# A change to a kernel

A Trainium2 kernel in raw Bass. Each change is traced through the code before it is run; then its result is given, and at the end why.

## The inputs

From the reference program:

~~~python
D_MODEL = 1024
BATCH = 1
SEQ = 512
DEPTH = 2
N_MIXERS = 2
N_CONV = (DEPTH + 1) // 2
N_ATTN = DEPTH // 2
CONV_WIDTH = 31
N_HEADS = 8
HEAD_DIM = D_MODEL // (2 * N_HEADS)
V_DIM = 2 * HEAD_DIM
Q_BLOCK = 128
NUM_BUCKETS = 32
MAX_EXACT = NUM_BUCKETS // 2
MAX_DISTANCE = 128
D_FF = int(math.ceil(8 * D_MODEL / 3 / 256) * 256)
PLE_DIM = 256
EPS = 1e-6
CHUNK = 64
A_HEADS = 8
A_HEAD_DIM = 64
A_WIDTH = A_HEADS * A_HEAD_DIM
IDX_HEADS = 8
IDX_DIM = 64
TOPK_MAX = 256
B_WIDTH = 512
B_GROUPS = 8
SHORT_CONV = 3
C_WIDTH = 512
POOL_WINDOWS = (2, 4, 8, 16)
C_GROUPS = len(POOL_WINDOWS)
C_GROUP_DIM = C_WIDTH // C_GROUPS
D_HEADS = 8
D_NOPE = 64
D_ROPE = 32
D_V = 64
Q_LORA = 384
KV_LORA = 256
ROPE_BASE = 10000.0
D_FF_2 = 2816
FFN_CONV = 3
LN_EPS = 1e-5
RMS_EPS = 1e-6
DN_ALPHA = (2 * DEPTH) ** 0.25
DN_BETA = (8 * DEPTH) ** -0.25
NEG = -1e30
EVEN_IN = sum(EVEN_SIZES)
EVEN_OUT = A_WIDTH + B_WIDTH
ODD_SIZES = (C_WIDTH, Q_LORA, KV_LORA, D_ROPE)
N_ODD = DEPTH // 2
def setup_inputs(seed=0):
    out = dict(first_inputs(seed))
    for name, value in second_inputs(seed + 1).items():
        if name != "x":
            out[name + "_2"] = value
    return out
def setup_inputs(seed=0):
    import zlib
    import numpy as np
    out = dict(_drawn_inputs(seed))
    spreads = {}
    factors = {'attn_lambda_k2': 2.992,
     'ple_norm_g': 3.713,
     'ada_b_2': 3.18,
     'ln_mix_g_2': 3.728,
     'ln_mix_b_2': 3.979,
     'ln_ffn_g_2': 3.982,
     'ln_ffn_b_2': 4.013,
     'q_norm_g_2': 8.0,
     'w_uq_2': 4.317,
     'kv_norm_g_2': 8.0}
    for name, (base, spread) in spreads.items():
        noise = np.random.default_rng([zlib.crc32(name.encode()), seed]).standard_normal(out[name].shape)
        drawn = base * np.exp(spread * noise) if base else spread * noise
        out[name] = __import__('jax').numpy.asarray(drawn.astype(out[name].dtype))
    for name, factor in factors.items():
        out[name] = (out[name] * factor).astype(out[name].dtype)
    return out
~~~

## The kernel

This version passes the check below. Parts that the changes do not touch are left out, as marked.

~~~python
import math
from contextlib import ExitStack
import concourse.bass as bass
import numpy as np
from concourse import mybir
F32 = mybir.dt.float32
F32R = mybir.dt.float32r
ALU = mybir.AluOpType
ACT = mybir.ActivationFunctionType
AX = mybir.AxisListType
P = 128
S = 512
D = 1024
DC = D // P
# ... lines 15 to 17 left out
HC = FC // 2
# ... lines 19 to 31 left out
QK_DIM = NOPE + ROPE
# ... lines 33 to 35 left out
BANKS = 4
# ... lines 37 to 45 left out
PARAM_AT, _n = {}, 0
for _name, _w in PARAM_WIDTHS:
    PARAM_AT[_name] = _n
    _n += _w
N_PARAMS = _n
# ... lines 51 to 67 left out
    stages, loads, tiles_after, split_no, width = {}, [], [], [], []
# ... lines 69 to 71 left out
        stages[name] = (len(loads), slots, tiles)
# ... lines 73 to 117 left out
class Step:
    def __init__(self, first, counter=None, unroll=0):
        self.first, self.counter, self.unroll = first, counter, unroll
    def at(self, f):
        if self.counter is None:
            return f(self.first)
        return f(self.first) + self.counter * (f(self.first + self.unroll) - f(self.first))
def run_steps(engine, n, body, unroll=4, peel=0, tail=0):
# ... lines 126 to 138 left out
        self.seen = {}
    def next(self, sem, n=1):
        self.seen[sem.name] = self.seen.get(sem.name, 0) + n
        return self.seen[sem.name]
    def take(self, sem, n):
        return self.next(sem, n) - n
class Chain:
    def __init__(self, engine, sem):
        self.engine, self.sem = engine, sem
        self.base = self.local = 0
        self.per, self.step_base = 0, 0
    def begin(self, per):
        self.base += self.local
        self.local, self.per = 0, per
    def step(self, st):
        assert self.local in (0, self.per), self.local
        self.local = 0
        self.step_base = st.at(lambda j: j * self.per)
    def end(self, n):
        assert self.local == self.per, self.local
        self.base += n * self.per
        self.local = self.step_base = 0
    def __call__(self, instruction, open_=0):
# ... lines 162 to 164 left out
def build(nc, a, out):
    stages, landed_due, tiles_after, split_no, slot_width, hi_free = plan_slots()
    n_slots = len(slot_width)
    with ExitStack() as ctx:
# ... lines 169 to 173 left out
        def sb(name, width, dt=F32):
            return region(width, (name, 0, width, dt))
        def sem(name):
            return ctx.enter_context(nc.semaphore(name))
        pairs = [region(SLOT, (f"weight_raw{s}", 0, SLOT, F32), (f"weight_lo{s}", 0, SLOT, F32R)) for s in range(RING)]
        raw, w_lo = [r for r, _ in pairs], [l for _, l in pairs]
        w_hi = [sb(f"weight_hi{s}", SLOT, F32R) for s in range(HI_RING)]
        h = sb("h", DC * S)
        u_hi, u_lo = sb("u_hi", DC * S, F32R), sb("u_lo", DC * S, F32R)
        act, act_hi, act_lo = region(FC * S, ("act", 0, FC * S, F32), ("act_hi", 0, HC * S, F32R),
                                     ("act_lo", HC * S, HC * S, F32R))
        arena = sb("arena", 8192)
        tmp = sb("tmp", 8 * S)
        par = sb("par", N_PARAMS)
        con = sb("con", N_CONSTS)
        p_sb, p_lo, p_hi = region(4 * S, ("p_sb", 0, 4 * S, F32), ("p_lo", 0, 2 * S, F32R), ("p_hi", 2 * S, 2 * S, F32R))
# ... lines 190 to 195 stand in the diff
            return t[:, c * S:(c + n) * S]
        def pcol(name, i=0):
            at = PARAM_AT[name] + i
            return par[:, at:at + 1]
        def pcol_at(name, st, f):
            if st.counter is None:
                return pcol(name, f(st.first))
            return par[:, bass.ds(st.at(lambda j: PARAM_AT[name] + f(j)), 1)]
        def chunk_at(t, st, f):
            if st.counter is None:
# ... lines 206 to 210 left out
        ident, flip, ones, ones64 = const("ident"), const("flip"), const("ones"), const("ones64")
        key_fold, chunkmask, ahead = const("key_fold"), const("chunkmask"), const("ahead")
        eps_rms, eps_ln = con[:, CONST_AT["eps"]:CONST_AT["eps"] + 1], con[:, CONST_AT["eps"] + 1:CONST_AT["eps"] + 2]
        sq = [chunk(tmp, 0), chunk(tmp, 1)]
        sum1, sum2 = chunk(tmp, 2), chunk(tmp, 3)
        rinv = [chunk(tmp, 4), chunk(tmp, 5)]
        act_tmp = [chunk(tmp, 6), chunk(tmp, 7)]
# ... lines 218 to 220 left out
        conv_out = arena[:, 0:DC * S]
# ... lines 222 to 258 left out
        def tap_diag(c, t):
            at = pe_base[c] + t
            src, at = (diag_early, at) if c < 5 else (diag_late, at - early_taps)
# ... lines 262 to 294 left out
        tile_used = sem("tile_used")
        h_ready = sem("h_ready")
        squared = sem("squared")
# ... lines 298 to 303 stand in the diff
        lat_ready = sem("lat_ready")
        key_turned = sem("key_turned")
# ... lines 306 to 308 left out
        rinv_done = sem("rinv_done")
        t_ready = sem("t_ready")
        hi_done = sem("hi_done")
        x_ready = sem("x_ready")
# ... lines 313 to 315 left out
        h_out = sem("h_out")
# ... lines 317 to 323 left out
        xn_ready = sem("xn_ready")
# ... lines 325 to 369 left out
        def _(sp):
# ... lines 371 to 377 left out
            def load(name, sources, unroll=4, only=None):
                k0, slots, _ = stages[name]
                def body(st):
                    s = (k0 + st.first) % RING
                    if k0 + st.first >= RING:
                        sp.wait_ge(tile_done, st.at(lambda j: tiles_after[k0 + j - RING]))
                    for dst, src in sources(st, raw[s]):
                        sp.dma_start(dst, src).then_inc(landed[s], 16)
# ... lines 386 to 399 left out
                def f(st, slot):
                    return [
                        (k_by(slot[:, 0:DC * P], DC, P), columns(wa, st, lambda j: at_a + j * P, P)),
                        (k_by(slot[:, DC * P:], kb, P), columns(wb, st, lambda j: at_b + j * P, P)),
                    ]
# ... lines 405 to 468 left out
            sp.wait_ge(tile_done, stages["e_out"][2] + 1)
# ... lines 470 to 482 left out
        def _(pe):
# ... lines 484 to 515 left out
                def body(st):
                    w = slot_of(name, st)
                    for i in range(2):
                        bank = open_tile(t0, st, 2, i)
                        for k in range(kc[i]):
                            mm = product(bank, cols(w, i, k), x[i](k), k == 0, k == kc[i] - 1)
                        mm.then_inc(tile_done, 1)
                    if behind:
                        behind(st.first)
# ... lines 525 to 552 left out
            def stage_down(name):
                t0 = stages[name][2]
                x0 = n.take(x_ready, HC)
                def body(st):
                    w = slot_of(name, st)
                    bank = open_tile(t0, st, 1, 0)
                    for k in range(HC):
                        if k in (0, HC - 1):
                            pe.wait_ge(x_ready, x0 + (HC - 1 if k == 0 else HC))
                        mm = product(bank, halves(w, lambda t: t[:, k * P:(k + 1) * P]),
                                     (chunk(act_hi, k), chunk(act_lo, k)), k == 0, k == HC - 1)
                    mm.then_inc(tile_done, 1)
                run_steps(pe, DC, body, 4)
            def rms_stat(adds=9):
# ... lines 567 to 577 stand in the diff
                for q in range(4):
                    mm = pe.matmul(ps[q * TURN:(q + 1) * TURN, 6, 0:48], const("fold"), rows[:, :, q], start=True, stop=True)
# ... lines 580 to 582 left out
                def body(st):
                    w = slot_of(name, st)
                    for i in range(2):
                        bank = open_tile(t0, st, 2, i)
                        for b in range(2):
                            for k in range(DC):
                                mm = product(bank[:, b * 256:(b + 1) * 256],
                                             halves(xu(k), lambda t: t[:, tok(2 * i + b)]),
                                             halves(w, lambda t: t[:, k * 256:(k + 1) * 256]), k == 0, k == DC - 1)
                        mm.then_inc(tile_done, 1)
                run_steps(pe, stages[name][1], body, 4)
            def attention(kind, behind_first=None):
# ... lines 595 to 598 left out
                    pe.wait_ge(tile_used, stages["e_out"][2] + BANKS)
                def score_tiles(g):
                    nonlocal item
                    for comp in range(C):
                        for b in range(NB):
# ... lines 604 to 612 left out
                            else:
                                seen = nk - 64
# ... lines 615 to 656 left out
            def qkv_attention():
                G = HEADS
                first = stages["qk0"][2]
                x0 = n.take(x_ready, DC)
                l0, s0, q0 = n.take(ln_done, G), n.take(scaled, 4 * G), n.take(squared, G)
# ... lines 662 to 780 left out
            pe.matmul(ps[:, 5, 0:2], ones[0:64, :], lam[0:64, 0:2], start=True, stop=True).then_inc(lam_mm, 1)
            rms_stat()
            def pe_taps(c):
# ... lines 784 to 788 left out
                for t in range(PE_TAPS[c]):
                    mm = pe.matmul(ps[:, 4 + c % 2], tap_diag(c, t), conv_in[c % 3][:, t:t + S], start=t == 0, stop=t == PE_TAPS[c] - 1)
# ... lines 791 to 797 stand in the diff
                    stage_gemm(f"up{i}{part}", wait=part == "a", stat=rms_stat if part == "a" else None)
                    stage_down(f"down{i}{part}")
# ... lines 800 to 837 left out
            pe.wait_ge(relu_done, n.seen["relu_done"])
            pe.wait_ge(tables_landed, 16)
            pe.wait_ge(rows_landed, 32 * HEADS)
# ... lines 841 to 851 stand in the diff
                    pe.matmul(ps[:, 4 if i < 3 else 5], ones, sq[i % 2], start=i in (0, 3), stop=i in (2, 4)).then_inc(stat_done, 1)
            def behind_input(j):
# ... lines 854 to 883 left out
            def pool_products():
# ... lines 885 to 889 left out
                    pe.matmul(bank, w[:, g * P:(g + 1) * P], pool_in[g][:, 16:], start=True, stop=True).then_inc(tile_done, 1)
                pe.wait_ge(tile_used, stages["o_out"][2] + BANKS)
# ... lines 892 to 902 stand in the diff
            link = Chain(dve, d_chain)
            ada_link = Chain(dve, ada_chain)
            items = [0]
            def read_tile(st, f):
                dve.wait_ge(tile_done, st.at(lambda j: f(j) + 1))
                return ps[:, f(st.first) % BANKS]
            def one_tile(t):
                return read_tile(Step(0), lambda _: t)
            def sums_begin(ln):
# ... lines 912 to 918 stand in the diff
                    dve.wait_ge(summed, st.at(lambda j: s0 + 2 + 2 * j))
                    dve.tensor_tensor(sum1, sum1, src, ALU.add).then_inc(summed, 1)
                dve.wait_ge(squared, st.at(lambda j: q0 + j + 1))
                if not ln:
                    dve.wait_ge(summed, st.at(lambda j: s0 + 1 + j))
                dve.tensor_tensor(sum2, sum2, sq[st.first % 2], ALU.add).then_inc(summed, 1)
            def low(t, hi, lo, count):
                dve.wait_ge(hi_done, count)
                dve.tensor_tensor(lo, t, hi.bitcast(F32), ALU.subtract).then_inc(x_ready, 1)
            def low_u(c, count, t=None):
                low(sq[c % 2] if t is None else t, chunk(u_hi, c), chunk(u_lo, c), count)
            def rms_apply(gain, gain_at):
                i0, x0 = n.take(hi_done, DC), n.take(x_ready, DC)
                n.take(t_ready, DC)
                dve.wait_ge(rinv_done, n.next(rinv_done))
                for c in range(DC + 1):
                    if c < DC:
                        if c >= 2 or x0:
                            dve.wait_ge(x_ready, x0 + max(c - 1, 0))
                        dve.scalar_tensor_tensor(sq[c % 2], chunk(h, c), pcol(gain, gain_at + c), rinv[0],
# ... lines 939 to 974 stand in the diff
                        g = mod[:, gate + st.first:gate + st.first + 1] if st.counter is None else \
                            mod[:, bass.ds(st.at(lambda j: gate + j), 1)]
                        if first:
                            t = act_tmp[st.first % 2]
                            link(dve.tensor_scalar(t, bank, g, None, ALU.mult))
                            dve.scalar_tensor_tensor(hc, hc, DN_ALPHA, t, ALU.mult, ALU.add).then_inc(tile_used, 1)
                        else:
                            dve.scalar_tensor_tensor(hc, bank, g, hc, ALU.mult, ALU.add).then_inc(tile_used, 1)
                        if sums:
                            dve.wait_ge(tile_used, st.at(lambda j: BANKS + t0 + j + 1))
                    elif bias is not None:
                        dve.scalar_tensor_tensor(hc, bank, pcol_at(bias, st, lambda j: j), hc,
                                                 ALU.add, ALU.add).then_inc(tile_used, 1)
                    elif scaled:
                        t = act_tmp[st.first % 2]
                        link(dve.tensor_tensor(t, bank, rinv[0], ALU.mult))
# ... lines 991 to 998 stand in the diff
                    i0, _ = n.take(hi_done, DC), n.take(x_ready, DC)
                    for c in range(DC):
                        dve.wait_ge(hi_done, i0 + c + 1)
                        dve.scalar_tensor_tensor(chunk(u_lo, c), chunk(h, c), pcol(gain[0], gain[1] + c), chunk(u_hi, c).bitcast(F32),
                                                 ALU.mult, ALU.subtract).then_inc(x_ready, 1)
                    sums_add(Step(DC - 1), base, chunk(h, DC - 1), ln)
                elif between:
# ... lines 1006 to 1014 stand in the diff
                acc = ada_acc
                for kk in range(2):
# ... lines 1017 to 1020 left out
                    else:
                        ada_link(dve.scalar_tensor_tensor(acc, ada_slot[kk], by, acc, ALU.mult, ALU.add))
                    dve.sem_inc(ada_used, 1)
                if s == 3:
# ... lines 1025 to 1031 left out
                    dve.tensor_reduce(rows, ada_turned.rearrange("p (b n) -> p b n", n=TURN), AX.X, ALU.add).then_inc(ada_fold, 1)
            def up_stage(i, part):
                t0 = stages[f"up{i}{part}"][2]
                a0, y0, i0, x0 = [n.take(s_, HC) for s_ in (act_done, t_ready, hi_done, x_ready)]
# ... lines 1036 to 1039 left out
                def body(st):
                    ada_link.step(st)
                    bank = read_tile(st, lambda j: t0 + 2 * j)
                    dve.tensor_tensor(act_tmp[st.first % 2], bank, rinv[0], ALU.mult).then_inc(gate_scaled, 1)
                    ada_step(i, st, jj)
                    bank = read_tile(st, lambda j: t0 + 2 * j + 1)
                    dve.wait_ge(act_done, st.at(lambda j: a0 + j + 1))
                    t = sq[st.first % 2]
                    dve.wait_ge(x_ready, st.at(lambda j: x0 + j))
                    dve.tensor_tensor(t, act_tmp[st.first % 2], bank, ALU.mult).then_inc(t_ready, 1)
                    dve.wait_ge(t_ready, st.at(lambda j: y0 + j + 1))
                    dve.sem_inc(tile_used, 2)
                    low(t, chunk_at(act_hi, st, lambda j: j), chunk_at(act_lo, st, lambda j: j), st.at(lambda j: i0 + j + 1))
# ... lines 1053 to 1058 left out
            def up_conv_stage(i, layer, part):
                t0 = stages[f"up{i}{part}"][2]
                a0, i0, x0 = n.take(act_done, 3 * HC), n.take(hi_done, HC), n.take(x_ready, HC)
# ... lines 1062 to 1083 left out
            def ple_stage(i, sums):
# ... lines 1085 to 1087 left out
                if sums:
                    base = sums_begin(False)
                link.begin(1)
                def body(st):
                    link.step(st)
                    bank = read_tile(st, lambda j: t0 + 2 * j)
                    dve.tensor_tensor(act_tmp[st.first % 2], bank, rinv[0], ALU.mult).then_inc(gate_scaled, 1)
                    if sums and st.first:
                        sums_add(Step(st.first - 1), base, chunk(h, st.first - 1), False)
                    bank = read_tile(st, lambda j: t0 + 2 * j + 1)
                    dve.wait_ge(act_done, st.at(lambda j: a0 + j + 1))
                    t = act_tmp[st.first % 2]
                    link(dve.tensor_tensor(t, t, bank, ALU.mult))
                    hc = chunk_at(h, st, lambda j: j)
                    dve.tensor_tensor(hc, hc, t, ALU.add).then_inc(tile_used, 2)
# ... lines 1103 to 1118 left out
            def qkv_attention():
# ... lines 1120 to 1122 left out
                i0 = n.take(hi_done, G)
# ... lines 1124 to 1128 left out
                r0, s0 = n.take(rinv_done, G), n.take(scaled, 4 * G)
# ... lines 1130 to 1205 left out
            def attention(kind, beside=None):
# ... lines 1207 to 1209 left out
                o0, s0 = n.take(o_done, G), n.take(scaled, 4 * G)
                n.take(squared, G if norm else 0)
                i0, x0 = [n.take(s_, G if norm else G // 2) for s_ in (hi_done, x_ready)]
# ... lines 1213 to 1292 left out
            base = sums_begin(False)
# ... lines 1294 to 1305 left out
            base = sums_begin(True)
# ... lines 1307 to 1317 left out
            def conv_taps(c):
# ... lines 1319 to 1337 left out
                if c == 0:
                    dve.wait_ge(pe_taps_done, 1)
                    link(dve.tensor_tensor(y, ps[:, 4], y, ALU.add))
                    dve.wait_ge(side_added, side_adds[1])
                    link(dve.tensor_tensor(y, y, side_acc[0], ALU.add))
                    dve.sem_inc(side_used, 1)
                dve.sem_inc(pe_taps_used, 1)
                dve.sem_inc(h_ready, 1)
            conv_gate(0)
            for c in range(DC):
                if c + 1 < DC:
# ... lines 1349 to 1358 stand in the diff
                    dve.wait_ge(bias_stored, 16)
                for part in "ab":
                    up_stage(i, part)
                    if part == "a":
                        dve.wait_ge(p_rounded, i + 1)
                        dve.tensor_tensor(p_lo[:], p_sb[:, 0:2 * S], p_hi[:].bitcast(F32), ALU.subtract).then_inc(p_ready, 1)
                    def late_steps(c):
                        if c in (1, 4):
                            ada_link.begin(0)
# ... lines 1368 to 1378 left out
            i0, _ = n.take(hi_done, DC), n.take(x_ready, DC)
# ... lines 1380 to 1428 left out
            for j in range(4):
# ... lines 1430 to 1432 left out
                dve.sem_inc(tile_used, 2)
                y = chunk(act, E_CV + j)
                link(dve.tensor_scalar(y, e_pad[:, 0:S], pcol("ev_conv_w", j * 3), None, ALU.mult))
                for t in (1, 2):
                    link(dve.scalar_tensor_tensor(y, e_pad[:, t:t + S], pcol("ev_conv_w", j * 3 + t), y, ALU.mult, ALU.add))
                topk_rounds(2)
            t0 = stages["e_gate"][2]
            for t in range(4):
                y = chunk(act, E_CV + t)
                link(dve.tensor_tensor(y, one_tile(t0 + t), y, ALU.mult))
                dve.sem_inc(tile_used, 1)
                dve.sem_inc(t_ready, 1)
            i0, _ = n.take(hi_done, 4), n.take(x_ready, 4)
# ... lines 1446 to 1458 stand in the diff
            for i in range(5):
                link(dve.tensor_copy(lat[i], one_tile(t0 + i)))
                dve.sem_inc(tile_used, 1)
            dve.wait_ge(tables_landed, 32)
            link(dve.tensor_tensor(key_parts, one_tile(t0 + 5), rope_tab[:, S:2 * S], ALU.mult))
            dve.sem_inc(tile_used, 1)
            dve.sem_inc(key_turned, 1)
            sums_of = [tmp[:, 2 * S:2 * S + POOLW], tmp[:, 6 * S:6 * S + POOLW]]
            first = small[:, 0:16]
            def pool_input(g):
                link(dve.memset(pool_in[g][:, 0:16], 0.0))
                link(dve.tensor_copy(pool_in[g][:, 16:], one_tile(stages["o_in"][2] + 6 + g)))
                dve.sem_inc(tile_used, 1)
            def pool_means(g):
                win = WINDOWS[g]
                src, k = pool_in[g], 1
                while k < win:
# ... lines 1476 to 1478 left out
                    src, k = dst, 2 * k
# ... lines 1480 to 1509 left out
            for hd in range(HEADS):
                link(dve.tensor_copy(act[0:NOPE, (8 + hd) * S:(9 + hd) * S], one_tile(t0 + hd)[0:NOPE]))
                dve.sem_inc(tile_used, 1)
# ... lines 1513 to 1515 left out
            for b in range(NB):
                link(dve.tensor_copy(chunk(v_sb, b), one_tile(t0 + HEADS + b)))
                dve.sem_inc(tile_used, 1)
            dve.sem_inc(odd_ready, 1)
            i0, _ = n.take(hi_done, 4), n.take(x_ready, 4)
            n.take(t_ready, 4)
            def pooled(g):
                if g == 0:
                    t0 = stages["o_pool"][2]
                    for i in range(4):
                        dve.tensor_scalar(pool_in[i][:, 16:], one_tile(t0 + i), pcol("pool_scale", i), None, ALU.mult).then_inc(t_ready, 1)
                    dve.wait_ge(t_ready, n.seen["t_ready"])
                    dve.sem_inc(tile_used, 4)
                if g in (2, 3):
                    for i in (2 * g - 4, 2 * g - 3):
# ... lines 1531 to 1541 stand in the diff
            def low_halves(name, first, last):
                k0 = stages[name][0]
                def body(st):
                    j = first + st.first
                    at = lambda x: k0 + first + x
                    r, width = (k0 + j) % RING, slot_width[k0 + j]
                    pool.wait_ge(w_rounded, st.at(lambda x: split_no[at(x)]))
                    pool.tensor_tensor(w_lo[r][:, 0:width], raw[r][:, 0:width], w_hi[(k0 + j) % HI_RING][:, 0:width].bitcast(F32),
                                       ALU.subtract).then_inc(w_ready, 1)
                run_steps(pool, last - first, body, 4, tail=1 if name == "o_in" else 0)
# ... lines 1552 to 1580 left out
            for name, (_, slots, _) in stages.items():
# ... lines 1582 to 1599 left out
                elif name in ("e_out", "o_out"):
                    low_halves(name, 0, 2)
                    normalise({"e_out": "dsa", "o_out": "mla"}[name])
# ... lines 1603 to 1606 left out
        def _(sc):
            n = Tally()
            link = Chain(sc, a_chain)
            def tile_ready(st, f):
# ... lines 1611 to 1621 stand in the diff
                else:
                    for c in range(DC):
                        body(Step(c))
            def split(k):
                st, f = (Step(0), lambda _: k) if isinstance(k, int) else k
# ... lines 1627 to 1633 left out
                sc.activation(w_hi[slot % HI_RING][:, 0:width], raw[slot % RING][:, 0:width], ACT.Copy).then_inc(w_rounded, 1)
# ... lines 1635 to 1637 left out
            def high(dst, src):
                sc.activation(dst, src, ACT.Copy).then_inc(hi_done, 1)
            def ln_table_ahead():
                sc.preload_act_table_set("natural_log")
            def residual(name, ln, per=2, gain=None):
# ... lines 1643 to 1650 left out
                else:
                    s0 = n.take(summed, 9)
# ... lines 1653 to 1665 left out
                if gain is not None:
                    link.begin(0)
                    sc.wait_ge(stat_done, n.next(stat_done))
# ... lines 1669 to 1672 left out
            def inverse_root(src, scale, eps, to, done=rinv_done, mark=None):
                link(sc.activation(to, src, ACT.Ln, bias=eps, scale=scale))
                if mark is not None:
                    sc.sem_inc(mark, 1)
                sc.activation(to, to, ACT.Exp, scale=-0.5).then_inc(done, 1)
            def rms():
                link.begin(0)
                sc.wait_ge(stat_done, n.next(stat_done))
                inverse_root(ps[:, 4], 1.0 / D, eps_rms, rinv[0])
                n.take(x_ready, DC)
# ... lines 1683 to 1697 stand in the diff
                n.next(x_ready)
                sc.activation(sq[c % 2], src, func, bias=bias, scale=scale)
# ... lines 1700 to 1714 stand in the diff
                    bank = tile_ready(st, lambda j: t0 + 2 * j + which)
                    sc.wait_ge(tile_used, st.at(lambda j: BANKS + t0 + 2 * j - 2))
                    bias = pcol_at("conv_b_pw1", st, lambda j: DC + j) if biased else con[:, CONST_AT["zero"]:CONST_AT["zero"] + 1]
                    sc.activation(act_tmp[st.first % 2], bank, func, bias=bias).then_inc(act_done, 1)
                return body
            def scaled_gates(func, count):
                a0 = n.take(gate_scaled, count)
                def body(st):
                    sc.wait_ge(gate_scaled, st.at(lambda j: a0 + j + 1))
                    t = act_tmp[st.first % 2]
                    sc.activation(t, t, func).then_inc(act_done, 1)
# ... lines 1726 to 1742 left out
                def body(st):
                    gate(st)
                    split_after(name, st)
                    sc.wait_ge(t_ready, st.at(lambda j: y0 + j + 1))
                    high(chunk_at(act_hi, st, lambda j: j), sq[st.first % 2])
                    if part == "a" or st.first < HC - 1:
                        ada_load(i, st, jj)
# ... lines 1750 to 1758 left out
                def body(st):
                    for k, (y, at) in enumerate([(act_tmp[st.first % 2], z), (rinv[st.first % 2], FC + z)]):
                        bank = tile_ready(st, lambda j: t0 + 2 * j + k)
                        tap = pcol_at("ffn_conv_w", st, lambda j: layer * 132 + (at + j) * 3 + 2)
                        sc.activation(y, bank, ACT.Copy, scale=tap).then_inc(act_done, 1)
                    split_after(name, st)
                    sc.wait_ge(h_ready, st.at(lambda j: h0 + j + 1))
                    y = rinv[st.first % 2]
                    sc.activation(y, y, ACT.Silu).then_inc(act_done, 1)
                    sc.wait_ge(t_ready, st.at(lambda j: y0 + j + 1))
                    high(chunk_at(act_hi, st, lambda j: j), sq[st.first % 2])
# ... lines 1770 to 1816 left out
            def qkv_attention():
# ... lines 1818 to 1840 left out
                for i in range(G + 3):
# ... lines 1842 to 1878 left out
                    if i < G:
                        for t in range(2):
                            sc.activation(rinv[t], rinv[t], ACT.Exp, scale=-0.5).then_inc(qk_root, 1)
                    if 0 <= i - 3 < G:
                        root = chunk(act, 8 + i - 3)
                        sc.activation(root, root, ACT.Exp, scale=-0.5).then_inc(rinv_done, 1)
# ... lines 1885 to 1889 left out
            sc.activation(cond, par[:, PARAM_AT["c"]:PARAM_AT["c"] + DC], ACT.Silu).then_inc(cond_ready, 1)
            sc.wait_ge(lam_mm, 1)
            sc.activation(lam[:, 2:4], ps[:, 5, 0:2], ACT.Exp).then_inc(lam_exp, 1)
            ln_table_ahead()
            sc.wait_ge(x_landed, 16 * DC)
            squares(lambda st: None, h, False, loop=False)
            split(0)
# ... lines 1897 to 1903 stand in the diff
                sc.activation(sq[c % 2], chunk(conv_out, c), ACT.Square).then_inc(squared, 1)
            for c in range(DC):
# ... lines 1906 to 1912 left out
                for i in range(SIDE_TAPS[c]):
                    tap = pcol("conv_dw_w", c * CONV + CONV - SIDE_TAPS[c] + i)
                    x = conv_in[c % 3][:, CONV - SIDE_TAPS[c] + i:CONV - SIDE_TAPS[c] + i + S]
                    m = side_adds[c] + i - 1
                    if i == 0:
                        if c >= 2:
                            sc.wait_ge(side_used, c - 1)
                        sc.activation(side_acc[c % 2], x, ACT.Identity, bias=pcol("conv_dw_b", c), scale=tap).then_inc(side_ready, 1)
                        continue
                    if m >= 3:
                        sc.wait_ge(side_added, m - 2)
# ... lines 1924 to 1930 stand in the diff
                swiglu(i, "a")
                sc.wait_ge(p_landed, 16 * (i + 1))
                sc.activation(p_hi[:], p_sb[:, 0:2 * S], ACT.Copy).then_inc(p_rounded, 1)
# ... lines 1934 to 1938 left out
                residual(f"down{i}b", False, 1, gain=("ple_norm_g", i * DC))
# ... lines 1940 to 1946 left out
                s0 = n.take(summed, 9)
# ... lines 1948 to 1984 left out
            for t in range(4):
                bank = tile_ready(Step(0), lambda _: stages["e_v"][2] + t)
                sc.activation(vv[:, 2 * (t % 2):2 * (t % 2) + 2, t // 2 * 256:(t // 2 + 1) * 256],
                              bank.rearrange("p (b n) -> p b n", b=2), ACT.Copy).then_inc(tile_used, 1)
                sc.wait_ge(tile_used, BANKS + stages["e_v"][2] + t + 1)
                sc.sem_inc(even_copied, 1)
# ... lines 1991 to 1994 left out
            for j in range(4):
                bank = tile_ready(Step(0), lambda _: t0 + 2 * j)
                sc.wait_ge(tile_used, BANKS + t0 + 2 * j - 2)
                sc.activation(act_tmp[j % 2], bank, ACT.Copy).then_inc(act_done, 1)
                split_after("e_conv", Step(j))
            splits("e_gate")
            sc.wait_ge(tile_done, stages["e_out"][2])
            n.take(x_ready, 4)
            for t in range(4):
                sc.wait_ge(t_ready, n.next(t_ready))
# ... lines 2005 to 2016 stand in the diff
            def lat_square(i):
                sc.wait_ge(tile_used, BANKS + t0 + i + 1)
                if i >= 2:
                    sc.wait_ge(stat_done, st0 + i - 1)
                sc.activation(sq[i % 2], lat[i], ACT.Square).then_inc(squared, 1)
# ... lines 2022 to 2029 left out
            sc.wait_ge(stat_done, st0 + 3)
            inverse_root(ps[:, 4], 1.0 / QL, eps_rms, rinv[0])
            sc.wait_ge(stat_done, st0 + 5)
            inverse_root(ps[:, 5], 1.0 / KVL, eps_rms, rinv[1])
            sc.wait_ge(key_folded, 1)
            for hd in range(HEADS):
                sc.activation(act[NOPE:P, (8 + hd) * S:(9 + hd) * S], ps[NOPE:P, 6], ACT.Copy).then_inc(key_copied, 1)
            split(stages["o_out"][0])
            split(stages["o_out"][0] + 1)
            y0, x0 = n.take(t_ready, 4), n.take(x_ready, 4)
            def pooled(g):
                if g in (1, 2):
                    for i in (2 * g - 2, 2 * g - 1):
                        sc.wait_ge(t_ready, y0 + i + 1)
# ... lines 2044 to 2055 stand in the diff
    ones64 = (p[:, None] // 64 == p[None, :] // 64).astype(np.float32)
    half = ROPE // 2
# ... lines 2058 to 2063 left out
    cols = [ident, ident[::-1], np.ones((P, P), np.float32), ones64, key_fold, chunkmask, ahead,
# ... lines 2065 to 2071 left out
    scale = np.float32(QK_DIM ** -0.5)
# ... lines 2073 to 2149 left out
~~~

## The check

Each version is built for the chip and then run in the instruction-level simulator with its race detector on. The run must end, and the outputs must be finite and agree with the reference within bounds. A version can fail by a data race, a semaphore race, a deadlock, NaN or inf, wrong values, a read of memory that it has not written, or a refusal by the build. The simulator fills memory that was never written with NaN and refuses most reads of bytes that still belong to an earlier tile.

## Change 1, to the kernel above

~~~diff
--- before.py
+++ after.py
@@ -190,6 +190,7 @@
         mod = sb("mod", 96)
         small = sb("small", 64)
         ada_rows = sb("ada_rows", 6 * D // TURN)
+        norm_gain, norm_shift = sb("norm_gain", 3 * DC), sb("norm_shift", 3 * DC)
         ps = ctx.enter_context(nc.psum_tensor("ps", [P, 8, S], F32))
         bias_rows = nc.dram_tensor("bias_rows", [HEADS, 640], F32).ap()
         def chunk(t, c, n=1):
@@ -298,6 +299,10 @@
         summed = sem("summed")
         stat_done = sem("stat_done")
         mean_done = sem("mean_done")
+        sums_ready = sem("sums_ready")
+        var_stat = sem("var_stat")
+        h_new = sem("h_new")
+        gains_ready = sem("gains_ready")
         odd_ready, index_ready = sem("odd_ready"), sem("index_ready")
         even_copied, rows_landed = sem("even_copied"), sem("rows_landed")
         index_copied, index_turned = sem("index_copied"), sem("index_turned")
@@ -567,11 +572,18 @@
                 n.take(squared, DC)
                 pe.wait_ge(summed, n.next(summed, adds))
                 pe.matmul(ps[:, 4], ones, sum2, start=True, stop=True).then_inc(stat_done, 1)
-            def ln_stat():
-                n.take(squared, DC)
-                pe.wait_ge(summed, n.next(summed, 18))
-                pe.matmul(ps[:, 4], ones, sum1, start=True, stop=True).then_inc(stat_done, 1)
-                pe.matmul(ps[:, 5], ones, sum2, start=True, stop=True).then_inc(stat_done, 1)
+            def ln_stat(last_chunk, chunk_made, adds=DC - 1):
+                n.take(summed, adds)
+                pe.wait_ge(sums_ready, n.next(sums_ready))
+                pe.matmul(ps[:, 4], ones, sum1, start=True, stop=False)
+                chunk_made()
+                pe.matmul(ps[:, 4], ones, last_chunk, start=False, stop=True).then_inc(stat_done, 1)
+                pe.wait_ge(sums_ready, n.next(sums_ready))
+                pe.matmul(ps[:, 5], ones, sum2, start=True, stop=False)
+                pe.wait_ge(squared, n.next(squared, DC))
+                pe.matmul(ps[:, 5], ones, sq[1], start=False, stop=True).then_inc(var_stat, 1)
+            def residual_stat(name):
+                ln_stat(chunk(h, DC - 1), lambda: pe.wait_ge(tile_used, BANKS + stages[name][2] + DC))
             def mod_vector():
                 pe.wait_ge(ada_summed, n.next(ada_summed))
                 rows = ada_rows.rearrange("p (c q) -> p c q", q=4)
@@ -791,7 +803,7 @@
                 mm.then_inc(pe_taps_done, 1)
             stage_gemm("pw1", behind=lambda c: pe_taps(c - 1) if c else None)
             pe_taps(DC - 1)
-            ln_stat()
+            ln_stat(chunk(conv_out, DC - 1), lambda: pe.wait_ge(h_ready, DC), adds=16)
             stage_gemm("pw2")
             for i in range(2):
                 for part in "ab":
@@ -841,11 +853,11 @@
             pe.wait_ge(even_copied, 20)
             attention("dsa")
             stage_gemm("e_out", order=(4, 5, 6, 7, 0, 1, 2, 3))
-            ln_stat()
+            residual_stat("e_out")
             for part in "ab":
                 stage_gemm(f"up2{part}", wait=part == "a")
                 stage_down(f"down2{part}")
-            ln_stat()
+            residual_stat("down2b")
             def lat_stats(chunks):
                 for i in chunks:
                     pe.wait_ge(squared, n.next(squared))
@@ -892,11 +904,11 @@
             pe.wait_ge(odd_ready, 1)
             attention("mla", pool_products)
             stage_gemm("o_out")
-            ln_stat()
+            residual_stat("o_out")
             for part in "ab":
                 stage_gemm(f"up3{part}", wait=part == "a")
                 stage_down(f"down3{part}")
-            ln_stat()
+            residual_stat("down3b")
         @block.vector
         def _(dve):
             n = Tally()
@@ -912,7 +924,7 @@
                 dve.memset(sum2, 0.0).then_inc(summed, 1)
                 if ln:
                     dve.memset(sum1, 0.0).then_inc(summed, 1)
-                return n.take(summed, 18 if ln else 9), n.take(squared, DC)
+                return n.take(summed, 16 if ln else 9), n.take(squared, DC)
             def sums_add(st, base, src, ln):
                 s0, q0 = base
                 if ln:
@@ -939,36 +951,56 @@
                                                  ALU.mult, ALU.mult).then_inc(t_ready, 1)
                     if c >= 1:
                         low_u(c - 1, i0 + c)
-            def ln_apply(src, gain, gain_at, last=False):
-                mean, var = sum1, sum2
+            def ln_apply(src, last=False):
+                var, root, full = sum2, ps[:, 6], ps[:, 7]
                 i0 = n.take(hi_done, 0 if last else DC)
                 n.take(x_ready, 0 if last else DC)
+                def centre(c):
+                    link(dve.scalar_tensor_tensor(chunk(src, c), ps[:, 4], -1.0 / D, chunk(src, c), ALU.mult, ALU.add))
+                def operand_low(c):
+                    dve.wait_ge(hi_done, i0 + c + 1)
+                    dve.tensor_tensor(chunk(u_lo, c), full, chunk(u_hi, c).bitcast(F32), ALU.subtract).then_inc(x_ready, 1)
                 dve.wait_ge(mean_done, n.next(mean_done))
-                link(dve.tensor_tensor(rinv[1], mean, mean, ALU.mult))
+                centre(0)
+                centre(1)
+                dve.wait_ge(var_stat, n.next(var_stat))
                 link(dve.scalar_tensor_tensor(var, ps[:, 5], 1.0 / D, rinv[1], ALU.mult, ALU.subtract))
                 link(dve.tensor_scalar(var, var, 0.0, None, ALU.max))
                 dve.sem_inc(var_done, 1)
+                centre(2)
+                centre(3)
                 dve.wait_ge(rinv_done, n.next(rinv_done))
-                for c in range(DC + 1):
-                    if c < DC:
-                        t = act_tmp[c % 2]
-                        if c >= 2:
-                            if last:
-                                dve.wait_ge(h_out, c - 1)
-                            else:
-                                dve.wait_ge(hi_done, i0 + c - 1)
-                        link(dve.tensor_tensor(t, chunk(src, c), mean, ALU.subtract))
-                        dve.scalar_tensor_tensor(t, t, pcol(gain, gain_at + c), rinv[0],
-                                                 ALU.mult, ALU.mult).then_inc(xn_ready, 1)
-                    if c >= 1 and not last:
-                        low_u(c - 1, i0 + c)
+                for c in range(DC):
+                    dve.tensor_tensor(chunk(src, c), chunk(src, c), root, ALU.mult).then_inc(xn_ready, 1)
+                    if c + 4 < DC:
+                        centre(c + 4)
+                    if c and not last:
+                        operand_low(c - 1)
+                if not last:
+                    operand_low(DC - 1)
+            def mixer_gains():
+                for i, (name, at, sh) in enumerate((("ln_mix", 0, 24), ("ln_ffn", 0, 48), ("ln_mix", DC, 72))):
+                    cut_ = slice(i * DC, (i + 1) * DC)
+                    col = lambda s: par[:, PARAM_AT[f"{name}_{s}"] + at:PARAM_AT[f"{name}_{s}"] + at + DC]
+                    scale_cols, shift_cols = mod[:, sh + 8:sh + 16], mod[:, sh:sh + 8]
+                    link(dve.tensor_tensor(norm_gain[:, cut_], col("g"), scale_cols, ALU.mult))
+                    link(dve.tensor_tensor(norm_shift[:, cut_], col("b"), scale_cols, ALU.mult))
+                    link(dve.tensor_tensor(norm_shift[:, cut_], norm_shift[:, cut_], shift_cols, ALU.add))
+                dve.sem_inc(gains_ready, 1)
             def residual(name, bias=None, gate=None, first=True, sums=True, scaled=False, gain=None, between=None):
                 t0 = stages[name][2]
                 ln = gate is not None
-                base = sums_begin(ln) if sums else None
+                base = sums_begin(False) if sums and not ln else None
+                if ln and sums:
+                    q0 = n.take(squared, DC)
+                    n.take(summed, DC - 1)
+                    sum_in = [ps[:, 6], ps[:, 7]]
+                if ln and first and name != "e_out":
+                    dve.wait_ge(h_new, n.next(h_new, DC))
                 link.begin(1 if (ln and first) or scaled else 0)
                 def body(st):
-                    link.step(st)
+                    if not (ln and sums):
+                        link.step(st)
                     bank = read_tile(st, lambda j: t0 + j)
                     hc = chunk_at(h, st, lambda j: j)
                     if ln:
@@ -991,8 +1023,24 @@
                         dve.tensor_tensor(hc, t, hc, ALU.add).then_inc(tile_used, 1)
                     else:
                         dve.tensor_tensor(hc, bank, hc, ALU.add).then_inc(tile_used, 1)
-                    if sums and not (gain and st.first == DC - 1):
+                    if ln and sums:
+                        sums_in_psum(st.first, hc)
+                    elif sums and not (gain and st.first == DC - 1):
                         sums_add(st, base, hc, ln)
+                def sums_in_psum(c, hc):
+                    for k, src in ((0, hc), (1, sq[c % 2])):
+                        if c == DC - 1:
+                            return
+                        if k:
+                            dve.wait_ge(squared, q0 + c + 1)
+                        if c == 0:
+                            link(dve.tensor_copy(sum_in[k], src))
+                        else:
+                            link(dve.tensor_tensor((sum1, sum2)[k] if c == DC - 2 else sum_in[k], sum_in[k], src, ALU.add))
+                        if k:
+                            dve.sem_inc(summed, 1)
+                        if c == DC - 2:
+                            dve.sem_inc(sums_ready, 1)
                 if gain:
                     for c in range(DC):
                         body(Step(c))
@@ -1006,9 +1054,15 @@
                     for c in range(DC):
                         body(Step(c))
                         between(c)
+                elif ln and sums:
+                    for c in range(DC):
+                        link.begin(0)
+                        body(Step(c))
+                    link.begin(0)
                 else:
                     run_steps(dve, DC, body, 4)
-                link.end(DC)
+                if not (ln and sums):
+                    link.end(DC)
             def ada_step(layer, st, jj):
                 first = jj(st.first)
                 s = first % 4
@@ -1349,10 +1403,12 @@
                     conv_gate(c + 1)
                 if c:
                     sums_add(Step(c - 1), base, chunk(conv_out, c - 1), True)
+                if c == DC - 1:
+                    dve.wait_ge(summed, n.seen["summed"])
+                    dve.sem_inc(sums_ready, 2)
                 conv_taps(c)
-            sums_add(Step(DC - 1), base, chunk(conv_out, DC - 1), True)
             link.begin(0)
-            ln_apply(conv_out, "conv_ln_g", 0)
+            ln_apply(conv_out)
             residual("pw2", bias="conv_b_pw2", gain=("ffn_norm_g", 0))
             for i in range(2):
                 if i == 0:
@@ -1446,13 +1502,14 @@
             n.take(t_ready, 4)
             for t in range(4):
                 low_u(4 + t, i0 + t + 1, chunk(act, E_CV + t))
+            mixer_gains()
             attention("dsa")
             residual("e_out", gate=16)
-            ln_apply(h, "ln_mix_g", 0)
+            ln_apply(h)
             for part in "ab":
                 up_conv_stage(2, 0, part)
                 residual(f"down2{part}", gate=40, first=part == "a", sums=part == "b")
-            ln_apply(h, "ln_ffn_g", 0)
+            ln_apply(h)
             link.begin(0)
             n.take(squared, 5)
             t0 = stages["o_in"][2]
@@ -1531,11 +1588,11 @@
                         low_u(i, i0 + i + 1, pool_in[i][:, 16:])
             attention("mla", pooled)
             residual("o_out", gate=48 + 16)
-            ln_apply(h, "ln_mix_g", DC)
+            ln_apply(h)
             for part in "ab":
                 up_conv_stage(3, 1, part)
                 residual(f"down3{part}", gate=48 + 40, first=part == "a", sums=part == "b")
-            ln_apply(h, "ln_ffn_g", DC, last=True)
+            ln_apply(h, last=True)
         @block.gpsimd
         def _(pool):
             inverses = [0]
@@ -1611,11 +1668,11 @@
                 sc.wait_ge(tile_done, st.at(lambda j: f(j) + 1))
                 return ps[:, f(st.first) % BANKS]
             def squares(wait, src, ln, loop=True):
-                s0 = n.take(summed, 18 if ln else 9)
+                s0 = n.take(summed, DC - 1 if ln else 9)
                 def body(st):
                     wait(st)
                     if loop or st.first >= 2:
-                        sc.wait_ge(summed, st.at(lambda j: s0 + (2 * j if ln else j)))
+                        sc.wait_ge(summed, st.at(lambda j: s0 + (j - 1 if ln else j)))
                     sc.activation(sq[st.first % 2], chunk_at(src, st, lambda j: j), ACT.Square).then_inc(squared, 1)
                 if loop:
                     run_steps(sc, DC, body, 4)
@@ -1683,15 +1740,29 @@
                 for c in range(DC):
                     sc.wait_ge(t_ready, n.next(t_ready))
                     high(chunk(u_hi, c), sq[c % 2])
-            def ln(eps, finish, last=False):
+            def ln(eps, src, func, gain, shift, then=None, last=False):
                 link.begin(0)
-                sc.wait_ge(stat_done, n.next(stat_done, 2))
-                sc.activation(sum1, ps[:, 4], ACT.Copy, scale=1.0 / D).then_inc(mean_done, 1)
+                sc.wait_ge(stat_done, n.next(stat_done))
+                sc.activation(rinv[1], ps[:, 4], ACT.Square, scale=1.0 / D).then_inc(mean_done, 1)
                 sc.wait_ge(var_done, n.next(var_done))
-                inverse_root(sum2, 1.0, eps, rinv[0])
+                link(sc.activation(sum2, sum2, ACT.Ln, bias=eps))
+                sc.activation(ps[:, 6], sum2, ACT.Exp, scale=-0.5).then_inc(rinv_done, 1)
+                x0 = n.take(x_ready, 0 if last else DC)
                 for c in range(DC):
                     sc.wait_ge(xn_ready, n.next(xn_ready))
-                    finish(c, act_tmp[c % 2])
+                    x = chunk(src, c)
+                    if last:
+                        sc.activation(x, x, func, bias=shift(c), scale=gain(c)).then_inc(h_out, 1)
+                        continue
+                    link(sc.activation(chunk(u_hi, c), x, func, bias=shift(c), scale=gain(c)))
+                    if c:
+                        sc.wait_ge(x_ready, x0 + c)
+                    sc.activation(ps[:, 7], x, func, bias=shift(c), scale=gain(c)).then_inc(hi_done, 1)
+                    if then and 1 <= c <= 4:
+                        then(c - 1)
+                if then:
+                    for c in range(4, DC):
+                        then(c)
             def operand(c, src, func, bias, scale=1.0):
                 if c >= 2:
                     sc.wait_ge(x_ready, n.seen.get(x_ready.name, 0) - 1)
@@ -1700,15 +1771,13 @@
                 sc.activation(chunk(u_hi, c), src, func, bias=bias, scale=scale).then_inc(hi_done, 1)
             def to_mixer(c, sh, scl):
                 operand(c, chunk(h, c), ACT.Identity, mod[:, sh + c:sh + c + 1], mod[:, scl + c:scl + c + 1])
-            def dn_finish(shift_name, at, sh, scl):
-                def f(c, xn):
-                    hc = chunk(h, c)
-                    if sh is None:
-                        sc.activation(hc, xn, ACT.Identity, bias=pcol(shift_name, at + c)).then_inc(h_out, 1)
-                    else:
-                        link(sc.activation(hc, xn, ACT.Identity, bias=pcol(shift_name, at + c)))
-                        to_mixer(c, sh, scl)
-                return f
+            def mixer_ln(i, name, at):
+                column = lambda t: lambda c: t[:, i * DC + c:i * DC + c + 1]
+                def new_h(c):
+                    sc.activation(chunk(h, c), chunk(h, c), ACT.Identity, bias=pcol(f"{name}_b", at + c), scale=pcol(f"{name}_g", at + c)).then_inc(h_new, 1)
+                if i == 0:
+                    sc.wait_ge(gains_ready, 1)
+                ln(eps_ln, h, ACT.Identity, column(norm_gain), column(norm_shift), new_h)
             def gates(name, func, which, biased=False):
                 t0 = stages[name][2]
                 def body(st):
@@ -1897,7 +1966,7 @@
             split(1)
             rms()
             sigmoid = gates("pw1", ACT.Sigmoid, 1, biased=True)
-            s0 = n.take(summed, 18)
+            s0 = n.take(summed, 16)
             def conv_square(c):
                 sc.wait_ge(h_ready, n.next(h_ready))
                 sc.wait_ge(summed, s0 + 2 * c)
@@ -1924,7 +1993,7 @@
                     sc.activation(side_prod[m % 3], x, ACT.Copy, scale=tap).then_inc(side_ready, 1)
             conv_square(DC - 2)
             conv_square(DC - 1)
-            ln(eps_rms, lambda c, xn: operand(c, xn, ACT.Silu, pcol("conv_ln_b", c)))
+            ln(eps_rms, conv_out, ACT.Silu, lambda c: pcol("conv_ln_g", c), lambda c: pcol("conv_ln_b", c))
             residual("pw2", False, gain=("ffn_norm_g", 0))
             for i in range(2):
                 ada_load(i, Step(0), lambda j: j)
@@ -2005,12 +2074,12 @@
                 high(chunk(u_hi, 4 + t), chunk(act, E_CV + t))
             attention("dsa")
             residual("e_out", True)
-            ln(eps_ln, dn_finish("ln_mix_b", 0, 24, 32))
+            mixer_ln(0, "ln_mix", 0)
             conv_taps(2, 0, "a")
             splits("down2a")
             conv_taps(2, 0, "b")
             residual("down2b", True, 1)
-            ln(eps_ln, dn_finish("ln_ffn_b", 0, 48, 48 + 8))
+            mixer_ln(1, "ln_ffn", 0)
             link.begin(0)
             t0 = stages["o_in"][2]
             st0 = n.take(stat_done, 5)
@@ -2044,12 +2113,12 @@
                         high(chunk(u_hi, i), pool_in[i][:, 16:])
             attention("mla", pooled)
             residual("o_out", True)
-            ln(eps_ln, dn_finish("ln_mix_b", DC, 48 + 24, 48 + 32))
+            mixer_ln(2, "ln_mix", DC)
             conv_taps(3, 1, "a")
             splits("down3a")
             conv_taps(3, 1, "b")
             residual("down3b", True, 1)
-            ln(eps_ln, dn_finish("ln_ffn_b", DC, None, None))
+            ln(eps_ln, h, ACT.Identity, lambda c: pcol("ln_ffn_g", DC + c), lambda c: pcol("ln_ffn_b", DC + c), last=True)
 def constant_arrays():
     p = np.arange(P)
     ident = np.eye(P, dtype=np.float32)
~~~

### Trace

1. Hunks in order.
- New SBUF `norm_gain` and `norm_shift` (24 columns each, 192 bytes per partition together). New semaphores `sums_ready`, `var_stat`, `h_new`, `gains_ready`.
- PE: `ln_stat` becomes two-part accumulations in banks 4 and 5, called for conv, `e_out`, `down2b`, `o_out`, `down3b`.
- DVE: the conv `summed` total goes from 18 to 16. `ln_apply` centres in place and reads banks 4 to 7. `mixer_gains` is new. LN residuals accumulate in banks 6 and 7.
- ACT: `squares` waits, `ln`, `mixer_ln` (writes `h` late) and the conv call change.

2. Do the conv counts of `summed` agree? `sums_begin(True)` gives 2, and `sums_add` for chunks 0 to 6 gives 14, total 16. PE takes `adds=16`, ACT takes 16, and DVE takes 16. `conv_square(7)` waits for s0+14, which is chunks 0 to 5 added, so sq[1] from chunk 5 is free. At c=7 DVE runs `sums_add(6)`, waits for all 16, then increments `sums_ready` by 2. PE waits for 1 and 2. The counts agree.

3. Can conv stall or collide? PE issues `pe_taps(7)` into bank 5 before `ln_stat`, so `conv_taps(7)` has its taps. The first stat matmul writes bank 4 while DVE may read bank 5 for chunk 7. Bank 4 held chunk 6, which DVE read before `conv_taps(6)` ended. PE then waits `h_ready` at `DC`, one increment per `conv_taps`. Bank 5 is written only after PE's `squared` wait or after `sums_ready` 2. The first bank-5 matmul, on sum2, follows the `h_ready` 8 wait in PE program order, so DVE has finished reading bank 5. The left-out lines do not show an earlier use of `h_ready`; the printed users begin with conv.

4. LN residual, `e_out`. c=0: `h` is written, `tile_used` is awaited, then bank 6 gets a copy of the chunk; after `squared` q0+1, bank 7 gets a copy of sq[0], and `summed` rises by 1. c=3: bank 6 += chunk 3 and bank 7 += sq[1]. c=6: the outputs go to sum1 and sum2 with a `sums_ready` increment after each. c=7 returns at once. `summed` rises by 7, matching the 7 taken by PE, ACT and DVE. Each tensor_tensor has one PSUM input and one SBUF input, which meets the limit of one PSUM tensor input that the Trainium skill's PSUM page gives for VectorE. Outputs are fp32.

5. ACT `squares`: j=2 waits s0+1, which means chunk 0's square was consumed; j=7 waits s0+6, chunk 5's. The formula stays linear for the looped form. No wait exceeds s0+7.

6. PE `residual_stat`: sum1 opens bank 4, then `tile_used` at BANKS+t0+8 orders the write of `h` chunk 7, and the matmul accumulates it. Bank 5 takes sum2, then sq[1] after 8 squares (7 % 2 = 1). No other first matmul falls into banks 4 or 5 between the halves, so no written bits are cleared inside a group.

7. Does `centre(0)` overwrite `h` while ACT still squares it? `mean_done` follows ACT's bank-4 read. DVE itself waited for squares 0 to 6 in its sums. Chunk 7 is centred only in loop trip c=3, after `var_stat`, which follows all 8 squares and the PE read of chunk 7. No gap remains. ACT's bank-4 read is complete at `mean_done`, so DVE's bank-4 reads do not meet it.

8. Variance: ACT writes mean squared to rinv[1], DVE computes ps5/D minus it into sum2 after `var_stat`, so PE's read of sum2 is done. ACT writes the root to bank 6 while DVE reads bank 4 for `centre(2)` and `centre(3)`; the banks differ. DVE reads bank 6 after `rinv_done`.

9. Bank 7 handover. ACT trip c writes `u_hi` with a link, waits `x_ready` x0+c, then writes bank 7 and increments `hi_done`. `operand_low(c-1)` waits i0+c, reads bank 7 and increments `x_ready`. c=0: no wait, and DVE's earlier sums in bank 7 ended before `var_done`. c=1: waits for `operand_low(0)`, which DVE reaches after scaling chunk 1. c=7: waits x0+7, then DVE closes with `operand_low(7)`. Reads and writes alternate, with no cycle.

10. `new_h`: trips c=1 to 4 write chunks 0 to 3, the tail writes 4 to 7, eight in all. Chunk c-1 was read for bank 7 at trip c-1; x0+c proves that read complete. DVE's scaling of each chunk precedes `xn_ready`. The next DVE writers wait `h_new` at 8 (`down2a`), 16 (`o_out`) and 24 (`down3a`); `e_out` comes before any. Second halves (`down2b`, `down3b`) follow on the same queue.

11. Algebra: x̂·g·scale + b·scale + shift is what the removed pair computed. Shifts 24, 48, 72 and scales 32, 56, 80 match the old arguments; `ln_ffn` uses offset 0 and `ln_mix` DC for i=2. Each gain write is linked before `gains_ready`, and ACT waits before its first use. Whether `mod[48:96]` is filled by then depends on left-out lines; the printed `up_stage` runs both ada layers earlier.

12. Chains: with `link.begin(0)` per trip, `base` absorbs the local count, no `step` is called, and `end` is skipped; the closing `begin(0)` leaves local at 0 for `ln_apply`. `down2a` keeps `step` and `end(DC)` with one link each.

13. Are banks 6 and 7 free at the first sum? `e_out` tile 0 needs every contraction chunk, attention output included, so attention's consumers have run as far as the printed lines show. `key_folded` in bank 6 follows DVE's `o_in` work, later than the root reads. In the last LN ACT now writes `h` in place; it increments `h_out` eight times, as before.

14. Weighing: no fault followed from any step. The riskiest new access is ACT's rewriting of bank 7 beside DVE's reads, closed by `sc.wait_ge(x_ready, x0 + c)`. The residual doubt is attention's hidden bank use and the unseen fill of `mod`. The forecast is a pass.

Verdict before the run: it passes the check (chance of passing: 80 in 100).

### Result

The version passed the check.

## Why change 1 passed

A near version failed with a data race:

~~~text
RaceCondition: Single-core race (core 0)
READ(tmp_66) without proper synchronization with prior op WRITE(tmp_66) which is DVE instruction #259, but this READ is only synchronized with DVE instructions through #256.
Prior Instruction I-10862 : DVE TensorTensor wait:S[summed]>=33 out=[dt.float32@tmp_66_set+1536:[[4096, 128], [1, 512]]] in=[dt.float32@tmp_66_set+1536:[[4096, 128], [1, 512]], dt.float32@tmp_66_set+512:[[4096, 128], [1, 512]]] op=AluOpType.add  update:S[summed]++1
[cut]
~~~

From that version to this one:

~~~diff
--- before.py
+++ after.py
@@ -573,5 +573,6 @@
                 pe.wait_ge(summed, n.next(summed, adds))
                 pe.matmul(ps[:, 4], ones, sum2, start=True, stop=True).then_inc(stat_done, 1)
-            def ln_stat(last_chunk, chunk_made):
+            def ln_stat(last_chunk, chunk_made, adds=DC - 1):
+                n.take(summed, adds)
                 pe.wait_ge(sums_ready, n.next(sums_ready))
                 pe.matmul(ps[:, 4], ones, sum1, start=True, stop=False)
@@ -803,5 +804,5 @@
             stage_gemm("pw1", behind=lambda c: pe_taps(c - 1) if c else None)
             pe_taps(DC - 1)
-            ln_stat(chunk(conv_out, DC - 1), lambda: pe.wait_ge(h_ready, DC))
+            ln_stat(chunk(conv_out, DC - 1), lambda: pe.wait_ge(h_ready, DC), adds=16)
             stage_gemm("pw2")
             for i in range(2):
~~~

The easiest place to break is PE's running count of `summed`. The new `ln_stat` waits on `sums_ready`, so it no longer needs `summed`, yet every later `rms_stat` still computes its target from the tally with `n.next(summed, adds)`. The line that keeps it right is `n.take(summed, adds)`, called with `adds=16` for conv and 7 by default for the residuals.

The counts are 9 for the first `rms_stat`, 16 for conv, then 9 for `pw2`, so the next `rms_stat` must wait for 34. The near version lacked the `take`: there it waited for 9 + 9 = 18, already met during conv.

The message fits exactly. I-10862 waits `S[summed]>=33`, writes `sum2` (offset 1536 of `tmp`) from `sq[1]` (offset 512), and its own increment makes 34: the last add of the `pw2` sums. The cut message does not name the reader; likely it is PE's `pe.matmul(ps[:, 4], ones, sum2, ...)` in `rms_stat`.

The deciding rule comes from the code: `Tally` targets are cumulative, so an engine that skips another's increments must still count them. What a chip would do with the early read is not run.

The trace in hindsight. The forecast was right. Steps 2 and 4 decided it: they matched PE's 16 for conv and 7 for each residual against DVE's and ACT's counts, which is the agreement the near version broke, though the trace did not carry the total on to the following `rms_stat` (34). Steps 3, 11 and 13 leaned on left-out lines: an earlier use of `h_ready`, the fill of `mod`, and attention's use of banks 6 and 7. Step 13 asked about those banks for residuals only, not for conv's `ln_apply`. The pass settles these doubts for the simulator; nothing is settled for a chip.

To carry over. When a wait on a cumulative semaphore is replaced by one on another semaphore, check that the engine's tally still advances past the increments it no longer waits for, by computing that engine's next target on the old semaphore.
